# PSUM output banks for the wide token block in the MoE experts: one pair held in common across the pre-branch expert, the ranked branches and the general loop

A Trainium2 kernel in Tile, reviewed for correctness before it was run.

## The reference

~~~python
import jax, jax.numpy as jnp
from jax import lax
import numpy as np
D_MODEL = 1024
BATCH = 1
SEQ = 256
DEPTH = 2
MLSTM_HEADS = 4
MLSTM_HEAD_DIM = D_MODEL // MLSTM_HEADS
MLSTM_WIDTH = MLSTM_HEADS * MLSTM_HEAD_DIM
MLSTM_CHUNK = 64
QK_CONV_WIDTH = 4
CONV_WIDTH = D_MODEL
SHORT_CONV_K = 3
D_FF = 3584
N_EXPERTS = 8
TOP_K = 2
N_DENSE = (DEPTH + 1) // 2
N_MOE = DEPTH // 2
ALPHA = (2 * DEPTH) ** 0.25
BETA = (8 * DEPTH) ** -0.25
LN_EPS = 1e-5
SPLIT_SIZES = (2 * MLSTM_WIDTH, MLSTM_WIDTH, MLSTM_WIDTH, MLSTM_HEADS, MLSTM_HEADS,
               CONV_WIDTH, CONV_WIDTH, CONV_WIDTH, D_MODEL, D_MODEL)
PROJ_WIDTH = sum(SPLIT_SIZES)
kernel_name = 'hybrid_mlstm_shortconv_moe_deepnorm'
def _split_points():
    pts, acc = [], 0
    for s in SPLIT_SIZES[:-1]:
        acc += s
        pts.append(acc)
    return pts
def layer_norm(x, g, b):
    xf = x.astype(jnp.float32)
    mu = xf.mean(-1, keepdims=True)
    var = jnp.square(xf - mu).mean(-1, keepdims=True)
    y = (xf - mu) * lax.rsqrt(var + LN_EPS) * g.astype(jnp.float32) + b.astype(jnp.float32)
    return y.astype(x.dtype)
def causal_depthwise_conv(u, w):
    K = w.shape[0]
    return lax.conv_general_dilated(
        u, w[:, None, :].astype(u.dtype), window_strides=(1,), padding=[(K - 1, 0)],
        dimension_numbers=('NWC', 'WIO', 'NWC'), feature_group_count=u.shape[-1])
def mlstm_chunkwise(q, k, v, i_pre, f_pre):
    Bsz, H, S, d = q.shape
    L = MLSTM_CHUNK
    nc = S // L
    f32 = jnp.float32
    lf = jax.nn.log_sigmoid(f_pre.astype(f32))
    li = i_pre.astype(f32)
    def chunks(t):
        t = t.astype(f32).reshape((Bsz, H, nc, L) + t.shape[3:])
        return jnp.moveaxis(t, 2, 0)
    qc, kc, vc, lic = chunks(q), chunks(k), chunks(v), chunks(li)
    bc = jnp.cumsum(chunks(lf), axis=-1)
    mask = jnp.tril(jnp.ones((L, L), dtype=bool))
    def step(carry, xs):
        C, n, m = carry
        qj, kj, vj, bj, lij = xs
        a = bj + m[..., None]
        Dm = bj[..., :, None] - bj[..., None, :] + lij[..., None, :]
        Dm = jnp.where(mask, Dm, -jnp.inf)
        mt = jnp.maximum(a, Dm.max(-1))
        W = jnp.exp(Dm - mt[..., None])
        scores = jnp.einsum('bhtk,bhsk->bhts', qj, kj) * W
        inter = jnp.exp(a - mt)
        num = jnp.einsum('bhts,bhsv->bhtv', scores, vj) \
            + inter[..., None] * jnp.einsum('bhtk,bhkv->bhtv', qj, C)
        den = scores.sum(-1) + inter * jnp.einsum('bhtk,bhk->bht', qj, n)
        h = num / jnp.maximum(jnp.abs(den), jnp.exp(-mt))[..., None]
        bL = bj[..., -1]
        g = bL[..., None] - bj + lij
        m_new = jnp.maximum(bL + m, g.max(-1))
        decay = jnp.exp(bL + m - m_new)
        ws = jnp.exp(g - m_new[..., None])
        kw = kj * ws[..., None]
        C_new = decay[..., None, None] * C + jnp.einsum('bhsk,bhsv->bhkv', kw, vj)
        n_new = decay[..., None] * n + kw.sum(-2)
        return (C_new, n_new, m_new), h
    init = (jnp.zeros((Bsz, H, d, d), f32), jnp.zeros((Bsz, H, d), f32), jnp.zeros((Bsz, H), f32))
    _, hs = lax.scan(step, init, (qc, kc, vc, bc, lic))
    return jnp.moveaxis(hs, 0, 2).reshape(Bsz, H, S, d)
def token_mixer(h, w_in, b_gates, conv_qk, hn_gain, conv_short, w_out):
    Bsz, S, _ = h.shape
    H, Dh, W = MLSTM_HEADS, MLSTM_HEAD_DIM, MLSTM_WIDTH
    p = h @ w_in
    qk, v, o, ig, fg, cb, cc, cx, ga, gb = jnp.split(p, _split_points(), axis=-1)
    qk = jax.nn.silu(causal_depthwise_conv(qk, conv_qk))
    q, k = jnp.split(qk, 2, axis=-1)
    heads = lambda t: t.reshape(Bsz, S, H, Dh).transpose(0, 2, 1, 3)
    i_pre = (ig + b_gates[:H]).transpose(0, 2, 1)
    f_pre = (fg + b_gates[H:]).transpose(0, 2, 1)
    hm = mlstm_chunkwise(heads(q), heads(k) * (Dh ** -0.5), heads(v), i_pre, f_pre)
    hm = hm.transpose(0, 2, 1, 3)
    mu = hm.mean(-1, keepdims=True)
    var = jnp.square(hm - mu).mean(-1, keepdims=True)
    hm = (hm - mu) * lax.rsqrt(var + LN_EPS) * hn_gain.reshape(H, Dh).astype(jnp.float32)
    y_a = jax.nn.sigmoid(o) * hm.reshape(Bsz, S, W).astype(h.dtype)
    y_b = cb * causal_depthwise_conv(cc * cx, conv_short)
    merged = jax.nn.sigmoid(ga) * y_a + jax.nn.sigmoid(gb) * y_b
    return merged @ w_out
def swiglu(h, w13, w2):
    a, b = jnp.split(h @ w13, 2, axis=-1)
    return (jax.nn.silu(a) * b) @ w2
def moe_ffn(h, w_router, w13, w2):
    Bsz, S, D = h.shape
    t = h.reshape(Bsz * S, D)
    logits = (t @ w_router).astype(jnp.float32)
    top_v, top_i = lax.top_k(logits, TOP_K)
    probs = jax.nn.softmax(top_v, axis=-1)
    gates = (jax.nn.one_hot(top_i, N_EXPERTS, dtype=jnp.float32) * probs[..., None]).sum(-2)
    out = jnp.zeros_like(t)
    for e in range(N_EXPERTS):
        out = out + gates[:, e, None].astype(t.dtype) * swiglu(t, w13[e], w2[e])
    return out.reshape(Bsz, S, D)
def setup_inputs(seed: int = 0) -> dict:
    key = jax.random.key(seed)
    ks = jax.random.split(key, 20)
    f32 = jnp.float32
    nrm = lambda k, shape, scale: jax.random.normal(k, shape, f32) * scale
    D, H, W, Wc = D_MODEL, MLSTM_HEADS, MLSTM_WIDTH, CONV_WIDTH
    b_gates = jnp.concatenate(
        [nrm(ks[5], (DEPTH, H), 0.1),
         jnp.linspace(3.0, 6.0, H, dtype=f32)[None, :] + nrm(ks[6], (DEPTH, H), 0.1)], axis=-1)
    return {
        'x': nrm(ks[0], (BATCH, SEQ, D), 1.0),
        'c': nrm(ks[1], (BATCH, D), 1.0),
        'w_ada': nrm(ks[2], (DEPTH, D, 6 * D), 0.5 * D ** -0.5),
        'b_ada': nrm(ks[3], (DEPTH, 6 * D), 0.02),
        'w_in': nrm(ks[4], (DEPTH, D, PROJ_WIDTH), D ** -0.5),
        'b_gates': b_gates,
        'conv_qk': nrm(ks[7], (DEPTH, QK_CONV_WIDTH, 2 * W), QK_CONV_WIDTH ** -0.5),
        'hn_gain': 1.0 + nrm(ks[8], (DEPTH, W), 0.05),
        'conv_short': nrm(ks[9], (DEPTH, SHORT_CONV_K, Wc), SHORT_CONV_K ** -0.5),
        'w_out': nrm(ks[10], (DEPTH, D, D), BETA * D ** -0.5),
        'ln_g': 1.0 + nrm(ks[11], (DEPTH, 2, D), 0.05),
        'ln_b': nrm(ks[12], (DEPTH, 2, D), 0.02),
        'dense_w13': nrm(ks[13], (N_DENSE, D, 2 * D_FF), D ** -0.5),
        'dense_w2': nrm(ks[14], (N_DENSE, D_FF, D), BETA * D_FF ** -0.5),
        'w_router': nrm(ks[15], (N_MOE, D, N_EXPERTS), D ** -0.5),
        'moe_w13': nrm(ks[16], (N_MOE, N_EXPERTS, D, 2 * D_FF), D ** -0.5),
        'moe_w2': nrm(ks[17], (N_MOE, N_EXPERTS, D_FF, D), BETA * D_FF ** -0.5),
    }
def reference(x, c, w_ada, b_ada, w_in, b_gates, conv_qk, hn_gain, conv_short, w_out,
              ln_g, ln_b, dense_w13, dense_w2, w_router, moe_w13, moe_w2):
    cond = jax.nn.silu(c)
    for l in range(DEPTH):
        mod = (cond @ w_ada[l] + b_ada[l])[:, None, :]
        sh_a, sc_a, g_a, sh_f, sc_f, g_f = jnp.split(mod, 6, axis=-1)
        h = x * (1 + sc_a) + sh_a
        y = token_mixer(h, w_in[l], b_gates[l], conv_qk[l], hn_gain[l], conv_short[l], w_out[l])
        x = layer_norm(ALPHA * x + (1 + g_a) * y, ln_g[l, 0], ln_b[l, 0])
        h = x * (1 + sc_f) + sh_f
        if l % 2 == 0:
            y = swiglu(h, dense_w13[l // 2], dense_w2[l // 2])
        else:
            y = moe_ffn(h, w_router[l // 2], moe_w13[l // 2], moe_w2[l // 2])
        x = layer_norm(ALPHA * x + (1 + g_f) * y, ln_g[l, 1], ln_b[l, 1])
    return x
_drawn_inputs = setup_inputs
def setup_inputs(seed=0):
    import zlib
    import numpy as np
    out = dict(_drawn_inputs(seed))
    spreads = {}
    factors = {'hn_gain': 3.098}
    for name, (base, spread) in spreads.items():
        noise = np.random.default_rng([zlib.crc32(name.encode()), seed]).standard_normal(out[name].shape)
        drawn = base * np.exp(spread * noise) if base else spread * noise
        out[name] = __import__('jax').numpy.asarray(drawn.astype(out[name].dtype))
    for name, factor in factors.items():
        out[name] = (out[name] * factor).astype(out[name].dtype)
    return out
~~~

## The kernel before

This version deadlocked:

~~~text
DeadlockException: Deadlock detected!
Tile bank_43427 (needed by I-43397, BassTileLoopBlock from kernel.py::1202) is waiting for a slot of tag 'bank' (without tag= or offset=, a tile's tag is its name) of pool 'psum' (bufs=8); only 2 of that tag's slots are held (by bank_8211, bank_8212), but this control-flow block can't start until as many are free as its body uses.
If the tiles on a line above must be live at the same time, raise bufs= for their tag or give some of them another tag.
  line 1326, in kernel: with _tile.TileContext(nc) as tc:
~~~

Parts that the change does not touch are left out, as marked.

~~~python
from collections import deque
from contextlib import ExitStack
import concourse.bass as bass
import concourse.tile as tile
from concourse import mybir
from concourse._compat import with_exitstack
from concourse.masks import make_identity
F32 = mybir.dt.float32
F32R = mybir.dt.float32r
BF = mybir.dt.bfloat16
I32 = mybir.dt.int32
AF = mybir.ActivationFunctionType
OP = mybir.AluOpType
AX = mybir.AxisListType
IN_ORDER = {mybir.EngineType.DVE, mybir.EngineType.Activation}
D = 1024
S = 256
H = 4
DH = 256
FF = 3584
NE = 8
KC = D // 128
STEPS = FF // 512
ALPHA = 4.0 ** 0.25
EPS = 1e-5
OFF = 1000.0
NRAW = 4
NRAW_MOE = 7
NHI = 7
NHI_MOE = 5
AHEAD = 4
LAST_PARTS = 8
NR = NE - 1
C_QK, C_V, C_O, C_IG, C_FG = 0, 2048, 3072, 4096, 4100
C_CB, C_CC, C_CX, C_GA, C_GB = 4104, 5128, 6152, 7176, 8200
SH_A, SC_A, G_A, SH_F, SC_F, G_F = range(6)
IN_GROUPS = [C_V, C_V + 512] + [C_QK + g * 512 for g in range(4)] + [
    c0 + h2 * 512 for h2 in range(2) for c0 in (C_CC, C_CX, C_CB, C_GB, C_O, C_GA)]
@with_exitstack
def trunk(ctx: ExitStack, tc: tile.TileContext, x, c, w_ada, b_ada, w_in, w_gates, b_gates, conv_qk,
# ... lines 41 to 43 left out
    V, A, T, G = nc.vector, nc.scalar, nc.tensor, nc.gpsimd
    const = ctx.enter_context(tc.tile_pool(name="const", bufs=1))
    wts = ctx.enter_context(tc.tile_pool(name="wts", bufs=1))
    big = ctx.enter_context(tc.tile_pool(name="big", bufs=6))
    half = ctx.enter_context(tc.tile_pool(name="half", bufs=5))
    rows = ctx.enter_context(tc.tile_pool(name="rows", bufs=1))
    small = ctx.enter_context(tc.tile_pool(name="small", bufs=2))
    before_moe = ctx.enter_context(ExitStack())
    dense = before_moe.enter_context(tc.tile_pool(name="dense", bufs=1))
    psum = ctx.enter_context(tc.tile_pool(name="psum", bufs=8, space=bass.MemoryType.PSUM))
    def bank(shape=(128, 512), name="bank"):
        return psum.tile(list(shape), F32, tag="bank", name=name)
    def t8(name, dt=F32):
        return big.tile([128, KC, S], dt, tag="t8", name=name)
    def tok8(name, dt=F32):
        return big.tile([128, 2, D], dt, tag="t8", name=name)
    def h4(name, dt=F32, shape=(128, 4, S)):
        return half.tile(list(shape), dt, tag="h4", name=name)
# ... lines 62 to 73 left out
    ring("raw", [wts.tile([128, 2048], F32, name=f"raw{i}") for i in range(NRAW)])
    for n in ("hi", "lo"):
        ring(n, [(wts if i < NHI_MOE else dense).tile([128, 1024], F32R, name=f"{n}{i}") for i in range(NHI)])
# ... lines 77 to 117 left out
    def convert_ahead(n, least=0):
        while sum(x[0] is not None for x in made) < n or len(made) < least:
            load_ahead(1)
            if not loaded:
# ... lines 122 to 155 left out
    ident = const.tile([128, 128], F32, name="ident")
    make_identity(nc, ident)
    both = const.tile([128, 64], F32, name="both")
    V.tensor_tensor(both, ident[:, 0:64], ident[:, 64:128], op=OP.add)
    ones = const.tile([128, 128], F32, name="ones")
    V.memset(ones, 1.0)
    neghalf = const.tile([128, 1], F32, name="neghalf")
    V.memset(neghalf, -0.5)
    cT = const.tile([128, 8], F32, name="cT")
    nc.scalar.dma_start(cT, c[0].rearrange("(p j) -> p j", j=8))
    cond = const.tile([128, 8], F32, name="cond")
# ... lines 167 to 169 left out
    def rows_to_cols(t, n, srcs):
        r = small.tile([128, 512], F32, tag="hf", bufs=2, name="prow")[0:n, 0:128]
        for d, src in srcs:
            nc.scalar.dma_start(r[d], src)
        pt = bank()
        T.transpose(pt[:, 0:n], r, ident[0:n, 0:n])
        A.copy(t, pt[:, 0:n])
    badaT = const.tile([128, 96], F32, name="badaT")
    rows_to_cols(badaT, 96, [(slice(0, 96), b_ada.rearrange("l (s p) -> (l s) p", p=128))])
    prm = [const.tile([128, 128], F32, name=f"prm{l}") for l in range(2)]
    bg = const.tile([64, 2], F32, name="bg")
# ... lines 181 to 195 left out
    wr = const.tile([128, KC, NE], F32, name="wr")
# ... lines 197 to 201 left out
    def ada_acc(l, s, hf, accs=None):
        c0 = s * D + hf * 512
        acc = accs or [dense.tile([128, 512], F32, tag=f"acc{i}", bufs=2 - i, name=f"acc{i}") for i in range(2)]
        for jh in range(2):
            raw = load((wada[l][:, (s * 2 + hf) * 2 + jh, :], 4))
            for jj in range(4):
# ... lines 208 to 210 left out
                else:
                    V.scalar_tensor_tensor(a, raw[:, jj], cond[:, j:j + 1], a, op0=OP.mult, op1=OP.add)
        if accs is None:
            V.tensor_tensor(acc[0], acc[0], acc[1], op=OP.add)
            return acc[0:1]
        return accs
    def ada_col(l, s, dst, plus, hf, accs=None):
        acc = ada_acc(l, s, hf, accs)
        def then():
            pt = bank((128, 4, 128))
            for cc in range(4):
                for i, a in enumerate(acc):
# ... lines 223 to 227 left out
    def ada_row(l, s, dst, hf):
# ... lines 229 to 232 left out
        def then():
            pt = bank()
            T.matmul(pt, ones, acc, start=True, stop=True)
            V.scalar_tensor_tensor(d, pt, 1.0, d, op0=OP.add, op1=OP.add)
# ... lines 237 to 246 left out
    def col_tasks(l, s, plus):
        dst = small.tile([128, 8], F32, tag="adac", bufs=4, name="adac")
        tasks.extend([lambda hf=hf: ada_col(l, s, dst, plus, hf) for hf in range(2)])
        return dst
    def row_tasks(l, s):
        dst = (rows if s == G_F else dense).tile([128, D], F32, tag="g1", name="g1")
        tasks.extend([lambda hf=hf: ada_row(l, s, dst, hf) for hf in range(2)])
        return dst
    def rsqrt_eps(dst, var):
        t = small.tile([128, 1], F32, tag="ve", bufs=4, name="ve")
# ... lines 257 to 260 left out
    def mean_rstd(st):
        mv = small.tile([128, 2], F32, tag="mv", name="mv")
        V.bn_aggr(mv, st)
        rstd = small.tile([128, 1], F32, tag="rstd", name="rstd")
        rsqrt_eps(rstd, mv[:, 1:2])
        return mv, rstd
    class Norm:
        def __init__(self, tb, y, xA, g1):
            self.tb, self.y, self.xA, self.g1 = tb, y, xA, g1
            self.r = h4("r", F32, (128, 2, 512))
            self.st = small.tile([128, 2, 6], F32, tag="st", name="st")
# ... lines 272 to 282 left out
    def ln_rows(l, i, scale=None):
# ... lines 284 to 286 left out
        nc.scalar.dma_start(b, bcast(ln_b[l, i], D))
        if scale is not None:
            A.mul(g, g, scale)
            A.mul(b, b, scale)
# ... lines 291 to 297 left out
    def fold(l, i, sc1, sh):
        g, b = lng_col(l, i)
        Gc = small.tile([128, 8], F32, tag="Gc", name="Gc")
        Bc = small.tile([128, 8], F32, tag="Bc", name="Bc")
# ... lines 302 to 305 left out
    def affine_tile(n, m):
        return small.tile([128, 512], F32, tag="hf", bufs=2, name="hf").rearrange("p (a b) -> p a b", a=n)[:, :, 0:m]
# ... lines 308 to 312 left out
    def z_turned(tb, z, q):
        pt = bank((128, 4, 128))
        for cc in range(4):
            ch = q * 4 + cc
# ... lines 317 to 355 left out
    def group_banks():
        return [bank((128, 2, S), name="grp") for _ in range(2)]
    def group_half(out_, hi, lo, kh):
        for k2, (whi, wlo) in enumerate(unit()):
# ... lines 360 to 386 left out
    def gates(mix, l, hi, lo):
# ... lines 388 to 391 left out
        grow = mix.tile([36, S], F32, name="grow")
        G.memset(grow, 0.0)
        gr = mix.tile([128, KC, 8], F32, name="graw")
        nc.scalar.dma_start(gr, w_gates[l])
        for src, dst in ((slice(4, 8), slice(0, 4)), (slice(0, 4), slice(32, 36))):
            A.copy(gst_hi[:, :, dst], gr[:, :, src])
            V.tensor_tensor(gst_lo[:, :, dst], gr[:, :, src], gst_hi[:, :, dst].bitcast(F32), op=OP.subtract)
        pg = bank()
        for k in range(KC):
            T.matmul(pg[:, 0:S], gst_hi[:, k], hi[:, k], start=k == 0, stop=False)
            T.matmul(pg[:, 0:S], gst_hi[:, k], lo[:, k], start=False, stop=False)
            T.matmul(pg[:, 0:S], gst_lo[:, k], hi[:, k], start=False, stop=k == KC - 1)
        f, e, bb, r = (mix.tile([4, S], F32, name=n) for n in ("gf", "ge", "gb", "gr"))
        M = f
# ... lines 406 to 417 left out
        gcol = mix.tile([128, 2, 36], F32, name="gcol")
        def then():
            pc = bank((128, 2, 36))
            for tb in range(2):
                T.transpose(pc[:, tb], grow[:, tb * 128:tb * 128 + 128], ident[0:36, 0:36])
# ... lines 423 to 436 left out
    def head_scores(mix, h, q, k, M, gcol):
        pM = bank()
        T.matmul(pM[:, 0:S], ident[0:H, h:h + 1].to_broadcast([H, 128]), M, start=True, stop=True)
        W = mix.tile([128, 384], F32, tag="W", bufs=2, name="W")
# ... lines 441 to 443 left out
        for d0 in (0, 256):
            G.affine_select(W[:, d0:d0 + 128], W[:, d0:d0 + 128], pattern=[[1, 128]], compare_op=OP.is_ge,
                            fill=0.0, base=0, channel_multiplier=-1)
        ps = bank()
        for c in range(2):
            T.matmul(ps[:, 0:256], k[:, 2 * h + c, 0:128], q[:, 2 * h + c, :], start=c == 0, stop=c == 1)
        for c in range(2):
            T.matmul(ps[:, 256:384], k[:, 2 * h + c, 128:256], q[:, 2 * h + c, 128:256], start=c == 0, stop=c == 1)
        P = mix.tile([128, 384], F32, tag="P", bufs=2, name="P")
        V.scalar_tensor_tensor(P, ps[:, 0:384], DH ** -0.5, W, op0=OP.mult, op1=OP.mult)
        return P
    def head_num(mix, v_ext, h, P, gcol):
        hms = []
        for tb in range(2):
            pn = bank()
            o = pn[:, 0:DH + 1]
            if tb == 0:
# ... lines 461 to 464 left out
            d = mix.tile([128, 2], F32, tag="den", bufs=2, name="den")
# ... lines 466 to 469 left out
            hm = mix.tile([128, DH], F32, tag="hm", bufs=4, name="hm")
            A.activation(hm, pn[:, 0:DH], AF.Copy, scale=d[:, 0:1])
            st = mix.tile([128, 6], F32, tag="hst", bufs=2, name="hst")
            V.bn_stats(st, hm)
            mv = mix.tile([128, 2], F32, tag="hmv", bufs=2, name="hmv")
            V.bn_aggr(mv, st)
            rstd = mix.tile([128, 1], F32, tag="hrs", bufs=2, name="hrs")
# ... lines 477 to 480 left out
    def head_out(h, hms, hmT):
        pt = bank((128, 2, S))
        for tb in range(2):
            for c in range(2):
# ... lines 485 to 487 left out
    def mixer(ctx, l, z, norms, Gc, Bc, xA, g1):
        mix = ctx.enter_context(tc.tile_pool(name=f"mix{l}", bufs=1))
        cpads = [mix.tile([128, 2, S + 3], F32, name=f"cpad{i}") for i in range(2)]
        upads = [mix.tile([128, 2, S + 2], F32, name=f"upad{i}") for i in range(1)]
# ... lines 492 to 495 left out
        v_ext = mix.tile([128, 2, H, DH + 1], F32, name="v_ext")
# ... lines 497 to 503 left out
        qk0 = None
        if norms is None:
            qk0 = group_banks()
            pvs = [[bank((128, 2, DH)) for _ in range(2)] for _ in range(2)]
            for kh in range(2):
                cond_half(kh)
# ... lines 510 to 524 left out
        else:
            pvs = [[], []]
            def v_half(cg, tb, kh, parts):
                if kh == 0:
                    pvs[cg].append(bank((128, 2, DH)))
                for k in range(kh * 4, kh * 4 + 4):
                    v_passes(pvs[cg][tb], tb, k, *parts[k // 2])
                if kh == 1:
                    v_out(pvs[cg][tb], cg, tb)
            parts = tokens_first(norms, z, Gc, Bc, hi, lo, lambda tb, kh, parts: v_half(0, tb, kh, parts))
            xA = xA(z)
            in_order[0] = True
# ... lines 537 to 614 left out
        lead[0] = 0
        y = [[bank() for _ in range(2)] for _ in range(2)]
        for u in range(2):
            for i, hl in enumerate(unit()):
# ... lines 619 to 627 left out
    def ffn(norms, gb, Gc, Bc, l, g1):
# ... lines 629 to 631 left out
        def down(j, ghi, glo):
            if j == 0:
                y.extend([bank() for _ in range(2)] for _ in range(2))
            if j < STEPS - 1:
                for u in range(2):
# ... lines 637 to 642 left out
        def up_tokens():
            s = h4("s", F32, (128, 2, 512))
            pas = {}
            def s_half(c0, tb, kh, parts):
                if kh == 0:
                    pas[tb] = bank()
                pa, ts = pas[tb], slice(tb * 128, tb * 128 + 128)
                for k in range(kh * 4, kh * 4 + 4):
# ... lines 651 to 654 left out
                elif kh == 1:
                    V.tensor_tensor(s[:, tb], pa, s[:, tb], op=OP.mult)
            parts = tokens_first(norms, z, Gc, Bc, hi, lo, lambda tb, kh, parts: s_half(0, tb, kh, parts))
            for tb in range(2):
                for kh in range(2):
                    s_half(FF, tb, kh, parts)
            ghi, glo = h4("g_hi", F32R), h4("g_lo", F32R)
            def then():
                for q in range(2):
                    pt = bank((128, 2, S))
                    for cc in range(2):
                        for tb in range(2):
# ... lines 667 to 693 left out
    def moe(ctx, norms, gb, Gc, Bc, l, g1):
# ... lines 695 to 715 left out
        const = ctx.enter_context(tc.tile_pool(name="mconst", bufs=1))
        small = ctx.enter_context(tc.tile_pool(name="msmall", bufs=2))
        xgs = ctx.enter_context(tc.tile_pool(name="xgs", bufs=1))
        reorder("raw", [xgs.tile([128, 2048], F32, name=f"raw_moe{i}") for i in range(NRAW_MOE - NRAW - 1)]
                + [big.tile([128, 2048], F32, tag="t8", name="raw_big")] + turns["raw"][1])
        iota8 = const.tile([128, 2, NE], F32, name="iota8")
        G.iota(iota8, pattern=[[0, 2], [1, NE]], base=0, channel_multiplier=0, allow_small_or_imprecise_dtypes=True)
        slots = [const.tile([128, 128], F32, name=f"slots{i}") for i in range(4)]
        for i in range(2):
            G.iota(slots[i], pattern=[[1, 128]], base=128 * i - int(OFF), channel_multiplier=0,
                   allow_small_or_imprecise_dtypes=True)
        for i, n in ((2, 64), (3, 32)):
            G.iota(slots[i].rearrange("p (a b) -> p a b", b=n), pattern=[[0, 128 // n], [1, n]], base=-int(OFF),
                   channel_multiplier=0, allow_small_or_imprecise_dtypes=True)
        before = const.tile([128, 128], BF, name="before")
# ... lines 731 to 733 left out
        ones_b = const.tile([128, 128], BF, name="ones_b")
        V.memset(ones_b, 1.0)
        lgT = small.tile([128, S], F32, tag="ss", bufs=4, name="lgT")[0:NE]
        def logits(tb):
            pl, ts = bank(), slice(tb * 128, tb * 128 + 128)
            for k in range(KC):
                T.matmul(pl[0:NE, 0:128], wr[:, k], hf[:, k, ts], start=k == 0, stop=k == KC - 1)
# ... lines 741 to 749 left out
        A.copy(lgT[:, 128:S], pls[1][0:NE, 0:128])
        pt = bank((128, 2, NE))
        for tb in range(2):
            T.transpose(pt[:, tb], lgT[:, tb * 128:tb * 128 + 128], ident[0:NE, 0:NE])
        def r8(name, n=NE, dt=F32):
            return const.tile([128, 2, n], dt, name=name)
# ... lines 756 to 767 left out
        V.tensor_tensor(mask, oh[0], oh[1], op=OP.add)
        pp = bank((128, 3, NE))
        for o, parts in ((2, ((ones_b, 0), (ones_b, 1))), (0, ((before, 0),)), (1, ((ones_b, 0), (before, 1)))):
            for i, (w, tb) in enumerate(parts):
# ... lines 772 to 779 left out
        ints = const.tile([128, NE], I32, name="ints")
        cnt = const.tile([128, NE], F32, name="cnt")
        V.tensor_copy(cnt, pp[:, 2])
        def order():
            key = const.tile([128, NR], F32, name="key")
            V.scalar_tensor_tensor(key, cnt[:, 0:NR], float(NE), iota8[:, 0, 0:NR], op0=OP.mult, op1=OP.subtract)
            above = const.tile([128, NR, NR], F32, name="above")
            V.tensor_tensor(above, key[:, None, :].to_broadcast([128, NR, NR]),
                            key[:, :, None].to_broadcast([128, NR, NR]), op=OP.is_gt)
            rank = const.tile([128, NR], F32, name="rank")
            V.tensor_reduce(rank, above, axis=AX.X, op=OP.add)
            sel_r = const.tile([128, NR, NR], F32, name="sel_r")
            V.tensor_tensor(sel_r, rank[:, None, :].to_broadcast([128, NR, NR]),
                            iota8[:, 0, 0:NR][:, :, None].to_broadcast([128, NR, NR]), op=OP.is_equal)
            def ranked(src, dst):
                t = small.tile([128, NR, NR], F32, tag="rk", bufs=1, name="rk")
                V.tensor_tensor(t, sel_r, src[:, None, 0:NR].to_broadcast([128, NR, NR]), op=OP.mult)
                V.tensor_reduce(dst, t, axis=AX.X, op=OP.add)
            eid = const.tile([128, NR], F32, name="eid")
            ranked(iota8[:, 0], eid)
            V.tensor_copy(ints[:, 0:NR], eid)
            cs = const.tile([128, NR], F32, name="cs")
            ranked(cnt, cs)
            over = const.tile([128, 3], F32, name="over")
            V.tensor_scalar(over[:, 0:1], cnt[:, NR:NE], 128.0, None, op0=OP.is_gt)
            V.tensor_scalar(over[:, 1:2], cs[:, 0:1], 192.0, None, op0=OP.is_gt)
            V.tensor_scalar(over[:, 2:3], cs[:, 1:2], 128.0, None, op0=OP.is_gt)
            most = const.tile([128, 1], F32, name="most")
            V.tensor_reduce(most, over, axis=AX.X, op=OP.max)
            heavy = const.tile([128, 1], F32, name="heavy")
            V.tensor_scalar(heavy, cs[:, 0:1], 128.0, None, op0=OP.is_gt)
            light = const.tile([128, 1], F32, name="light")
            V.tensor_scalar(light, heavy, -1.0, 1.0, op0=OP.mult, op1=OP.add)
            few = const.tile([128, 2], F32, name="few")
# ... lines 814 to 817 left out
            least = const.tile([128, 2], F32, name="least")
# ... lines 819 to 824 left out
            for tb in range(2):
                ranked(pos[:, tb], pos_r[:, tb])
                ranked(gate[:, tb], gate_r[:, tb])
            for dst, src, o0, o6 in ((pos_x, pos_r, -128.0, -64.0), (gate_x, gate_r, 0.0, 0.0)):
                V.tensor_scalar(dst, col(src, 0), o0, heavy, op0=OP.add, op1=OP.mult)
                t = small.tile([128, 2, 1], F32, tag="px", name="px")
# ... lines 831 to 833 left out
        def xset(odd):
            odd %= 2
            if odd not in sets:
                t = (big.tile([128, 2, KC, 128], F32R, tag="t8", name="x_parts1") if odd else
                     xgs.tile([128, 2, KC, 128], F32R, name="x_parts0"))
                sets[odd] = t[:, 0], t[:, 1]
            return sets[odd]
        class Block:
            def __init__(self, hi, lo, place, ready=None):
                self.hi, self.lo, self.place, self.ready = hi, lo, place, ready
                self.tiles, self.side = 128 // hi.shape[-1], lo is None
            def fewer(self, n, slot):
                return Block(self.hi[:, :, 0:n], None, (*self.place[0:2], slot), self.ready)
        def narrow(pieces):
            return pieces[0][2] is slots[2]
        def places(blocks, dt):
            Dm = small.tile([128, 2, len(blocks), 128], dt, tag="Dm", bufs=1, name="Dm")
# ... lines 851 to 856 left out
        def gather_z(block, odd):
            Dm, (hi, lo) = places([[block]], F32), xset(odd)
            for c2 in range(KC // 2):
                t = affine_tile(2, 128)
                cs = slice(2 * c2, 2 * c2 + 2)
                for i2 in range(2):
                    ch = 2 * c2 + i2
                    pt = bank((128, 128))
                    for tb in range(2):
                        T.matmul(pt, z[:, tb, ch * 128:ch * 128 + 128], Dm[tb], start=tb == 0, stop=tb == 1)
# ... lines 867 to 869 left out
        def gather(blocks, dsts, spread=True):
# ... lines 871 to 874 left out
            def channel(ch):
                left[0] -= 1
                pt = bank((128, 2, n, 128))
                copy = A.copy if ch % 2 == 0 else V.tensor_copy
                for r in runs:
# ... lines 880 to 885 left out
                for i, d in enumerate(dsts):
# ... lines 887 to 889 left out
                    for o in range(2):
                        copy(d[o][:, ch], pt[:, o, i])
            bits.extend([lambda ch=ch: channel(ch) for ch in range(KC)])
            if not spread:
                bits_left(0)
# ... lines 895 to 901 left out
        def back(block):
            pc, gc, slot = block
            pt = bank()
            for tb in range(2):
                t = small.tile([128, 128], F32, tag="Gt", bufs=1, name="Gt")
                V.tensor_scalar(t, slot, pc[:, tb], gc[:, tb], op0=OP.is_equal, op1=OP.mult)
                T.transpose(pt[:, tb * 128:tb * 128 + 128], t, ident)
            gs = small.tile([128, 1], F32, tag="gs", bufs=4, name="gs")
            V.tensor_reduce(gs, pt[:, 0:S], axis=AX.X, op=OP.add)
            DT = small.tile([128, S], F32, tag="DT", bufs=3, name="DT")
# ... lines 912 to 917 left out
        def activations(b):
            if b.side:
                return small.tile([128, 256], F32, tag="ss", bufs=4, name="ss")[:, 0:512 // b.tiles]
            return small.tile([128, 512], F32, tag="ms", bufs=2, name="ms")
        def over_halves(xs, n, wide, side):
            both_ = len({b.side for b in xs}) > 1
            kept = []
            for i, (whi, wlo, raw) in enumerate(w for _ in range(n) for w in unit(3, both_)):
                kept.append(raw)
                if not xs[0].side:
                    wide(i, whi, wlo)
                elif not both_:
                    side(i, raw)
            if both_:
                for i, raw in enumerate(kept):
                    side(i, raw)
                using.clear()
                convert_ahead(lead[0])
        def up(xs, s):
            first = s is None
            s = [activations(b) for b in xs] if first else s
            srcs = [bank() for _ in xs]
            def wide(k2, whi, wlo):
                for b, src in zip(xs, srcs):
                    for kk in range(0 if b.side else 2):
                        k = k2 * 2 + kk
                        passes(src, b.hi[:, k], b.lo[:, k], whi[:, kk], wlo[:, kk], k == 0, k == KC - 1)
            def side(k2, raw):
                for b, src in zip(xs, srcs):
                    for kk in range(2 if b.side else 0):
                        k = k2 * 2 + kk
                        side_by_side(b, src, b.hi[:, k], raw[:, kk], k == 0, k == KC - 1)
            over_halves(xs, 2, wide, side)
            for src, dst in zip(srcs, s):
                src = src[:, 0:dst.shape[1]]
                if first:
                    A.activation(dst, src, AF.Silu)
                else:
                    V.tensor_tensor(dst, src, dst, op=OP.mult)
            return s
        def turned(xs, s):
            out_ = []
            for b, s_ in zip(xs, s):
                n = s_.shape[1] // 128
                pt = bank((128, n, 128))
                for cc in range(n):
                    T.transpose(pt[:, cc], s_[:, cc * 128:cc * 128 + 128], ident)
                if b.lo is None:
                    ghi, glo = small.tile([128, 2, 128], F32, tag="mg", bufs=3, name="mg")[:, 0:n], None
                    A.copy(ghi, pt)
                else:
                    ghi, glo = (small.tile([128, n, 128], F32R, tag=f"mg{p}", bufs=2, name=f"mg_{p}")
                                for p in ("hi", "lo"))
                    split(ghi, glo, pt)
                out_.append((ghi, glo))
            return out_
        def ybanks(xs):
            return [bank() if b.side else [bank(), bank()] for b in xs]
        def down(xs, j, ys, gs_):
            def ends(cc):
                return j == 0 and cc == 0, j == STEPS - 1 and cc == 3
            def a_bit():
                if bits:
                    bits.popleft()()
            def wide(cc, whi, wlo):
                for b, y, (ghi, glo) in zip(xs, ys, gs_):
                    for hf_ in range(0 if b.side else 2):
                        hs = slice(hf_ * 512, hf_ * 512 + 512)
                        passes(y[hf_], ghi[:, cc], glo[:, cc], whi[:, 0, hs], wlo[:, 0, hs], *ends(cc))
                a_bit()
            def side(cc, raw):
                for b, y, (g, _) in zip(xs, ys, gs_):
                    if b.side:
                        n, p = g.shape[1], 128 // b.tiles
                        side_by_side(b, y, g[:, cc % n, cc // n * p:cc // n * p + p], raw[:, 0], *ends(cc))
                if xs[0].side:
                    a_bit()
            over_halves(xs, 2, wide, side)
        def next_ys():
            ys_ring.rotate(1)
            return ys_ring[0]
        def combine(b, y, gs, DT):
            ys = next_ys()
            n = 1024 // b.tiles
            if b.tiles == 4:
                G.memset(ys, 0.0)
            for c in range(2 if b.tiles < 4 else 4):
                cs = slice(c * 512, c * 512 + 512) if b.tiles == 1 else slice(0, n)
                ps = slice(c * 32, c * 32 + 32) if b.tiles == 4 else slice(0, 128)
                src = y[c] if b.tiles == 1 else y[ps, cs]
                dst = ys[ps, c * n // 512, c * n % 512:c * n % 512 + n] if b.tiles == 4 else ys[:, c]
                if b.tiles == 2 and c:
                    continue
                g1_ = {1: g1, 2: g1_parts[:, 0], 4: g1_parts[:, 1]}[b.tiles][ps, cs]
                V.scalar_tensor_tensor(dst, src, gs[ps], g1_, op0=OP.mult, op1=OP.mult)
            def add(tb):
                pos_ = [bank() for _ in range(2)]
                for hf_, po in enumerate(pos_):
                    ps = slice(hf_ * 64, hf_ * 64 + 64) if b.tiles == 2 else slice(0, 128)
                    T.matmul(po, DT[ps, tb * 128:tb * 128 + 128], ys[ps, 0 if b.tiles == 2 else hf_], start=True,
                             stop=True)
                for hf_, po in enumerate(pos_):
                    a = acc[:, tb, hf_ * 512:hf_ * 512 + 512]
                    V.tensor_tensor(a, po, a, op=OP.add)
            bits.extend([lambda tb=tb: add(tb) for tb in range(2)])
        def bits_left(n):
            while len(bits) > n:
                bits.popleft()()
        def last_norm():
# ... lines 1027 to 1030 left out
            for tb in range(2):
                st = small.tile([128, 2, 6], F32, tag="fst", name="fst")
# ... lines 1033 to 1081 left out
        def run(parts, at):
# ... lines 1083 to 1087 left out
            for ex, j, what in parts:
                if what == "down" and any(e is ex and i == j for e, i, _ in behind_):
                    turn_all()
                part(ex, j, what)
# ... lines 1092 to 1100 left out
            bits_left(0)
        x_last = [gather_z((col(pos, last), col(gate, last), slots[0]), 0)]
        convert_ahead(NHI_MOE)
        lead[0] = NHI_MOE
        order_.close()
        V.tensor_tensor(e2, m[1], m[0], op=OP.subtract)
        A.activation(e2, e2, AF.Exp)
        V.tensor_scalar(p[1], e2, 1.0, None, op0=OP.add)
        V.reciprocal(p[0], p[1])
        V.tensor_tensor(p[1], e2, p[0], op=OP.mult)
        for i in range(2):
            V.tensor_tensor(oh[i], oh[i], p[i].to_broadcast([128, 2, NE]), op=OP.mult)
        V.tensor_tensor(gate, oh[0], oh[1], op=OP.add)
        gate0 = r8("gate0")
        V.tensor_copy(gate0, gate)
        order()
        hhi, hlo = tok8("h_hi", F32R), tok8("h_lo", F32R)
        for tb in range(2):
            for q in range(2):
                pt = bank((128, 4, 128))
                for cc in range(4):
                    T.transpose(pt[:, cc], hf[:, q * 4 + cc, tb * 128:tb * 128 + 128], ident)
                ds = slice(q * 512, q * 512 + 512)
                split(hhi[:, tb, ds], hlo[:, tb, ds], pt.rearrange("p a b -> p (a b)"))
        acc = residual(z, *gb)
        regs = [nc.values_load(ints[0:1, r:r + 1], engines=[mybir.EngineType.SP], min_val=0, max_val=last)
                for r in range(NR)]
        w_r = [(dyn(moe_w13, r), dyn(moe_w2, r)) for r in regs]
        def ranked_block(r):
            return col(pos_r, r), col(gate_r, r), slots[0]
        def first_and_last():
            return gather([[ranked_block(0)], [(pos_x, gate_x, slots[2]), (*ranked_block(NR - 1)[0:2], slots[2])]],
                          [xset(1), x_pair])
        x_pair = h4("x_pair", F32, (128, KC, 128))
        g1_parts = h4("g1_parts", F32, (128, 2, 512))
        ys_ring = deque(h4("ys", F32, (128, 2, 512)) for _ in range(2))
        for t in ys_ring:
            G.memset(t[:, 0, 0:1], 0.0)
        for i, p in ((0, 64), (1, 32)):
            for c in range(128 // p):
                ps, n = slice(c * p, c * p + p), 8 * p
                A.copy(g1_parts[ps, i, 0:n], g1[ps, c * n:c * n + n])
        x_pairs = big.tile([128, 2, KC, 128], F32, tag="t8", name="x_pairs")
        G.memset(x_pairs[:, 0, 0, 0:1], 0.0)
        x_first = []
        e_last = Expert((units_of(moe_w13[last]), units_of(moe_w2[last])), x_last)
        last_parts = parts_of(e_last)
        run(last_parts[0:LAST_PARTS], {(e_last, 1): lambda: x_first.extend(first_and_last())})
        first = [(Expert(w_r[NR - 1], [], "plain"), 0, "up"), last_parts[LAST_PARTS]]
        plan.extend(u for p in first for u in part_units(*p))
        convert_ahead(NHI_MOE)
        load_ahead(2 * NRAW_MOE)
        early = state()
        def rest_of_last():
            restore(early)
            e = Expert(e_last.w, e_last.xs)
            e.ys, e.bk, e.s, e.s_done, e.g = list(e_last.ys), list(e_last.bk), e_last.s, e_last.s_done, e_last.g
            return e
        def ranked(x_0, x_6, narrow):
            e7 = rest_of_last()
            xs = [x_0] + [[] for _ in range(NR - 2)] + [x_6]
            ex = [Expert(w, x, "plain" if r >= NR - narrow else "split") for r, (w, x) in enumerate(zip(w_r, xs))]
            ex[0].kind = "both" if len(x_0) > 1 else "split"
            heavy_ = parts_of(e7, *ex[:NR - narrow])[LAST_PARTS:]
            light_ = parts_of(*ex[:NR - narrow - 1:-1])
            cost = [3 if len(e.xs) == 2 else 1 for e, _, _ in heavy_]
            end = sum(cost) if narrow > 1 else sum(c for c, p in zip(cost, heavy_) if p[0] in (e7, ex[0]))
            order__, done, i = [], 0, 0
            for n, p in enumerate(light_):
                order__.append(p)
                while (p[2] == "down" or not n) and i < len(heavy_) and done * (len(light_) - 4) <= end * n:
                    order__.append(heavy_[i])
                    done, i = done + cost[i], i + 1
            order__ += heavy_[i:]
            assert [p[1:] for p in order__[0:2]] == [p[1:] for p in first] and order__[0][0] is ex[-1]
            def fetch(blocks, rs, dsts):
                got = gather([[(*ranked_block(r)[0:2], slots[2 if r >= NR - narrow else 0]) for r in b]
                              for b in blocks], dsts)
                for r, x in zip(rs, got):
                    ex[r].xs.append(x)
            at = {(ex[r], 2): lambda r=r: fetch([[r + 1]], [r + 1], [xset(r)]) for r in range(NR - narrow - 1)}
            rs = list(range(NR - 2, NR - narrow - 1, -1))
            if rs:
                at[ex[-1], 2] = lambda: fetch([rs[i:i + 2] for i in range(0, len(rs), 2)], rs,
                                              [x_pairs[:, i] for i in range(len(rs) // 2)])
            lead[0] = NHI_MOE
            plan.extend(u for p in order__[len(first):] for u in part_units(*p))
            run(order__, at)
            assert not plan and not made and not loaded
            last_norm()
        def general():
            e7 = rest_of_last()
            for q in (plan, loaded, made):
                q.clear()
            parts = parts_of(e7)[LAST_PARTS:]
            plan.extend(u for p in parts for u in part_units(*p))
            run(parts, {})
            lead[0] = 0
            ctr = const.tile([128, 1], F32, name="ctr")
            V.memset(ctr, 0.0)
            V.memset(gate0[:, :, last:NE], 0.0)
            with tc.For_i(0, NE, 1) as e:
                one = small.tile([128, 2, NE], F32, tag="one", name="one")
                V.tensor_scalar(one, iota8, ctr, None, op0=OP.is_equal)
                pg = small.tile([128, 3, 2, 1], F32, tag="pg", name="pg")
                for i, src in enumerate((pos, gate0, gate)):
                    t = small.tile([128, 2, NE], F32, tag="one2", name="one2")
                    V.tensor_tensor(t, one, src, op=OP.mult)
                    V.tensor_reduce(pg[:, i], t, axis=AX.X, op=OP.add)
                V.tensor_scalar(ctr, ctr, 1.0, None, op0=OP.add)
                bls = [(pg[:, 0], pg[:, 1 + i], slots[i]) for i in range(2)]
                xs = gather([[bl] for bl in bls], [xset(i) for i in range(2)], False)
                ex = Expert((dyn(moe_w13, e), dyn(moe_w2, e)), xs)
                parts = [(ex, j, p) for j in range(STEPS) for p in ("up a", "up b", "down")]
                plan.extend(u for p in parts for u in part_units(*p))
                for _, j, p in parts:
                    if p == "down":
                        ex.g = turned(xs, ex.s_done)
                    if (j, p) == (STEPS - 1, "down"):
                        ex.bk = [back(bl) for bl in bls]
                    part(ex, j, p)
                bits_left(0)
            last_norm()
        x0, xx, x6 = x_first
        choice = nc.values_load(ints[0:1, NR:NE], min_val=0, max_val=9)
        ways = [lambda: ranked([x0, xx.fewer(32, slots[3])], [x6], 5), lambda: ranked([x0, xx], [x6], 5), lambda: ranked([x0, xx], [x6], 3),
                lambda: ranked([x0, xx], [x6], 1), lambda: ranked([x0], [x6], 3),
                lambda: ranked([x0], [xx, x6], 1), general]
        def choose(n):
            if n == len(ways) - 1:
                ways[n]()
            else:
                with tc.If(choice < n + 1) as cond_:
                    ways[n]()
                with cond_.Else():
                    choose(n + 1)
        choose(0)
    def layer_units(w13, w2, parts=False):
        w13, w2 = units_of(w13), units_of(w2)
        out_ = []
        for j in range(STEPS + 1):
            a, b = (cols(w13, j), cols(w13, STEPS + j)) if j < STEPS else ([], [])
            d = rows_of(w2, j * 2 - 2) if j else []
            out_ += a + d + b if parts else a + b + d
        return out_
    def mixer_units(l):
        win = units_of(w_in[l])
        return [u for group in range(len(IN_GROUPS)) for u in cols(win, group)] + rows_of(units_of(w_out[l]), 0, 4)
    def expect_start(kh):
        us = mixer_units(0)
        plan.extend([us[kh], us[2 + kh], us[4 + kh]])
        if kh == 1:
            plan.extend(us[6:])
            plan.extend(layer_units(dense_w13, dense_w2))
            plan.extend(mixer_units(1))
            plan.extend(layer_units(moe_w13[NE - 1], moe_w2[NE - 1], True)[0:2 * LAST_PARTS])
    sh0, sc0 = (small.tile([128, 8], F32, tag="adac", bufs=4, name="adac") for _ in range(2))
    def cond_half(hf):
        parts = []
        for s, dst, plus in ((SH_A, sh0, 0.0), (SC_A, sc0, 1.0)):
            a = h4("accs", F32, (128, 2, 512))
            parts.append(ada_col(0, s, dst, plus, hf, [a[:, 0], a[:, 1]]))
        for then in parts:
            then()
    def first_residual(z):
# ... lines 1266 to 1269 left out
    for l in range(2):
        if l == 0:
            Gc, Bc, res = sc0, sh0, first_residual
        else:
            z = tok8("z")
            Gc, Bc = fold(0, 1, sc1, sh)
            res = lambda z, gb=gb: residual(z, *gb)
        g1 = row_tasks(l, G_A)
        sh, sc1 = col_tasks(l, SH_F, 0.0), col_tasks(l, SC_F, 1.0)
# ... lines 1279 to 1288 left out
_INS = ['x', 'c', 'w_ada', 'b_ada', 'w_in', 'w_gates', 'b_gates', 'conv_qk', 'hn_gain', 'conv_short', 'w_out', 'ln_g',
# ... lines 1290 to 1308 left out
_OUTS = [((1, 256, 1024), 'float32')]
def kernel(**inputs):
# ... lines 1311 to 1318 left out
    for name in _INS:
        a = _np.ascontiguousarray(inputs[name])
        arrays[f"in_{name}_dram"] = a
        args.append(nc.dram_tensor(f"in_{name}_dram", a.shape, _mybir.dt.from_np(a.dtype), kind="ExternalInput").ap())
    for i, (shape, dtype) in enumerate(_OUTS):
        dt = _mybir.dt.from_np(_np.dtype(dtype))
        args.append(nc.dram_tensor(f"out_{i}_dram", shape, dt, kind="ExternalOutput").ap())
# ... lines 1326 to 1331 left out
~~~

## The change

The first wide block of every expert now accumulates its down projection in one fixed pair of PSUM banks, `ywide`, instead of drawing a fresh pair from the `bank` ring each time. The last expert is already part-way through when the runtime choice is made, so its pair stays occupied through all branches. Letting later experts and the `For_i` body of `general` reuse that pair cuts the number of fresh banks they need. The build should then be able to place the loop, which previously could not start.

~~~diff
--- before.py
+++ after.py
@@ -971,9 +971,9 @@
                     split(ghi, glo, pt)
                 out_.append((ghi, glo))
             return out_
         def ybanks(xs):
-            return [bank() if b.side else [bank(), bank()] for b in xs]
+            return [bank() if b.side else ywide if b is xs[0] else [bank(), bank()] for b in xs]
         def down(xs, j, ys, gs_):
             def ends(cc):
                 return j == 0 and cc == 0, j == STEPS - 1 and cc == 3
             def a_bit():
@@ -1142,8 +1142,9 @@
                 A.copy(g1_parts[ps, i, 0:n], g1[ps, c * n:c * n + n])
         x_pairs = big.tile([128, 2, KC, 128], F32, tag="t8", name="x_pairs")
         G.memset(x_pairs[:, 0, 0, 0:1], 0.0)
         x_first = []
+        ywide = [bank() for _ in range(2)]
         e_last = Expert((units_of(moe_w13[last]), units_of(moe_w2[last])), x_last)
         last_parts = parts_of(e_last)
         run(last_parts[0:LAST_PARTS], {(e_last, 1): lambda: x_first.extend(first_and_last())})
         first = [(Expert(w_r[NR - 1], [], "plain"), 0, "up"), last_parts[LAST_PARTS]]
@@ -1222,9 +1223,10 @@
                 bits_left(0)
             last_norm()
         x0, xx, x6 = x_first
         choice = nc.values_load(ints[0:1, NR:NE], min_val=0, max_val=9)
-        ways = [lambda: ranked([x0, xx.fewer(32, slots[3])], [x6], 5), lambda: ranked([x0, xx], [x6], 5), lambda: ranked([x0, xx], [x6], 3),
+        ways = [lambda: ranked([x0, xx.fewer(32, slots[3])], [x6], 5),
+                lambda: ranked([x0, xx], [x6], 5), lambda: ranked([x0, xx], [x6], 3),
                 lambda: ranked([x0, xx], [x6], 1), lambda: ranked([x0], [x6], 3),
                 lambda: ranked([x0], [xx, x6], 1), general]
         def choose(n):
             if n == len(ways) - 1:
~~~

## The check

The check is the build for the chip, then a run in the instruction-level simulator with its race detector on. The run must end, and the outputs must be finite and agree with the reference within bounds. The ways it can end:

A. it passes
B. a data race: two accesses to the same memory (SBUF, PSUM or DRAM) that nothing orders, a PSUM bank conflict among them
C. a semaphore race: a wait that different increments can meet, or an increment or clear that is not ordered with a wait and can change what the wait sees
D. deadlock or hang: instructions wait on each other for ever, whether the build finds the cycle, the simulator stops, or the run times out
E. NaN or inf turns up in an output or on the way
F. wrong values: finite, but they differ from the reference by more than the check allows
G. a read of memory that was never written or still holds another tile's data, or an access out of bounds
H. the build refuses the kernel: no space, an operand or instruction that the hardware rules do not allow, or a check of the builder such as low-precision accumulation
I. the chip stops the program with an error

## The review, before the run

**Python and shapes.** `ybanks` closes over `ywide`, which is assigned before the first `run(...)`, so the name is bound in time. A tile takes its slot at first write, so the early `bank()` calls hold nothing until the last expert's first `down`. `b.side` is tested first, so narrow blocks still get their single bank. `combine` reads `y[c]` for `tiles == 1`, and `ywide` is a two-entry list like the one it replaces. Safe. The re-wrapped `ways` list is unchanged.

**Reuse of `ywide` between experts.** Expert r+1's down matmul overwrites the pair that expert r's `combine` reads on VectorE. Tile orders the two because they are now accesses to one tile. Accumulation restarts through `ends(cc)`, whose start is `j == 0 and cc == 0`. By the Trainium skill's PSUM page, a first matmul clears the written-bits of its bank over the quadrants written, and each half has its own bank. The deferred `add` bits read `ys` and `DT` in SBUF, not `ywide`.

Only one wide expert should be in its down steps at a time. Light experts have `lo is None`, so they never touch the pair. In the loop, the back edge separates trips. The cost is lost double buffering, not wrong values.

**32-token path.** For `tiles == 4`, `combine` fills four diagonal pieces: rows 32c, columns 256c. It uses `G.memset(ys, 0.0)` first, and `g1_parts[:, 1]` has the matching layout. Consistent.

**Banks in the loop.**
- Before, the body's program-order peak was 4 y banks plus 2 `srcs`, which is 6. Greedy overlap in `gather` can take more.
- The two held tiles in the message are consistent with `e_last.ys`, which the loop body never touched.
- Now the held pair is `ywide`, which the body does use. Its fresh peak is 2 y plus 2 `srcs`, which is 4, against 6 free.
- If the builder counts a used outer tile against the body's supply, this closes. If the body still needs 8 free banks, it does not.

**Other rings that cross the branch.** This is the place of least trust.
- The cut is at `LAST_PARTS = 8`. `layer_units(..., True)` orders units as a, d, b, so the eight parts appear to be a0 b0 a1 d0 b1 a2 d1 b2.
- Step 2 is therefore finished on the up side, but its down part runs after the choice. `rest_of_last` carries `e.s_done` and `e.g` into every branch.
- So either the turned activations (`tag=f"mg{p}", bufs=2`) or the untransposed ones (`tag="ms", bufs=2`) are written before the `If` and read in all branches. The y pair was still held inside `general` after its last use there. The same lifetime leaves one of the two slots of that tag occupied.
- The loop body has two wide blocks, both gathered into `xset` pairs. `activations` takes two `ms` tiles per step.
- `turned` takes two `mghi` and two `mglo`. All are live together, because `wide(cc, ...)` walks both blocks inside each `cc`.
- The demand is 2, the free count is 1, and nothing inside the loop can release the outer tile.
- The ranked branches survive because each expert there has at most one wide block.
- The old message named only `bank`, the earlier need in body order. A block that stops at its first missing tag would hide this second shortage.
- The change raises no `bufs=` for `ms`, `mghi` or `mglo`, and gives the last expert no tags of its own.
- `DT` (bufs=3) and `gs` (bufs=4) hold at most one outer tile against two needed, so they fit.

**Races, semaphores, rules.** All synchronisation is Tile's. No manual semaphore is touched. Operand rules and PSUM shapes are unchanged by the edit. Numerics are unchanged: same passes, same order per expert.

**What remains open.** The body of `run`, which decides whether `s` or `g` crosses the branch, is partly not shown. Either choice leads to a two-slot ring. If the tool's earlier report listed every short tag, the suspicion would be wrong and the build would go through.

Chances: A 29%, B 2%, C 1%, D 58%, E 1%, F 4%, G 2%, H 2%, I 1%.

Forecast: D.

## The result

The version deadlocked.

~~~text
DeadlockException: Deadlock detected!
Tile mg_hi_43582 (needed by I-43349, BassTileLoopBlock from kernel.py::1203) is waiting for a slot of tag 'mghi' of pool 'msmall' (bufs=2); only 1 of that tag's slots is held (by mg_hi_8447), but this control-flow block can't start until as many are free as its body uses.
If the tiles on a line above must be live at the same time, raise bufs= for their tag or give some of them another tag.
  line 1328, in kernel: with _tile.TileContext(nc) as tc:
~~~

## The repair

A later version passed the same check. Against the failing version:

~~~diff
--- before.py
+++ after.py
@@ -23,19 +23,19 @@
 STEPS = FF // 512
 ALPHA = 4.0 ** 0.25
 EPS = 1e-5
 OFF = 1000.0
 NRAW = 4
 NRAW_MOE = 7
 NHI = 7
 NHI_MOE = 5
 AHEAD = 4
-LAST_PARTS = 8
+LAST_STEPS = 2
 NR = NE - 1
 C_QK, C_V, C_O, C_IG, C_FG = 0, 2048, 3072, 4096, 4100
 C_CB, C_CC, C_CX, C_GA, C_GB = 4104, 5128, 6152, 7176, 8200
 SH_A, SC_A, G_A, SH_F, SC_F, G_F = range(6)
 IN_GROUPS = [C_V, C_V + 512] + [C_QK + g * 512 for g in range(4)] + [
     c0 + h2 * 512 for h2 in range(2) for c0 in (C_CC, C_CX, C_CB, C_GB, C_O, C_GA)]
 @with_exitstack
 def trunk(ctx: ExitStack, tc: tile.TileContext, x, c, w_ada, b_ada, w_in, w_gates, b_gates, conv_qk,
           hn_gain, conv_short, w_out, ln_g, ln_b, dense_w13, dense_w2, w_router, moe_w13,
@@ -1063,20 +1063,20 @@
             if what in ("up", "up a"):
                 ex.s = up(ex.xs, None)
             if what in ("up", "up b"):
                 ex.s_done = up(ex.xs, ex.s)
         def part_units(ex, j, what):
             w13, w2 = ex.w
             return ((cols(w13, j, ex.kind) if what in ("up", "up a") else [])
                     + (cols(w13, STEPS + j, ex.kind) if what in ("up", "up b") else [])
                     + (rows_of(w2, j * 2, 2, ex.kind) if what == "down" else []))
-        def parts_of(*exs):
-            steps = [(ex, j) for ex in exs for j in range(STEPS)]
+        def parts_of(*runs):
+            steps = [(ex, j) for ex, j0, j1 in runs for j in range(j0, j1)]
             out_ = []
             for i, (ex, j) in enumerate(steps):
                 ups = ["up"] if ex.kind == "plain" else ["up a", "up b"]
                 out_.append((ex, j, ups[0]))
                 if i:
                     out_.append((*steps[i - 1], "down"))
                 out_ += [(ex, j, p) for p in ups[1:]]
             return out_ + [(*steps[-1], "down")]
         def run(parts, at):
@@ -1139,39 +1139,38 @@
         for i, p in ((0, 64), (1, 32)):
             for c in range(128 // p):
                 ps, n = slice(c * p, c * p + p), 8 * p
                 A.copy(g1_parts[ps, i, 0:n], g1[ps, c * n:c * n + n])
         x_pairs = big.tile([128, 2, KC, 128], F32, tag="t8", name="x_pairs")
         G.memset(x_pairs[:, 0, 0, 0:1], 0.0)
         x_first = []
         ywide = [bank() for _ in range(2)]
         e_last = Expert((units_of(moe_w13[last]), units_of(moe_w2[last])), x_last)
-        last_parts = parts_of(e_last)
-        run(last_parts[0:LAST_PARTS], {(e_last, 1): lambda: x_first.extend(first_and_last())})
-        first = [(Expert(w_r[NR - 1], [], "plain"), 0, "up"), last_parts[LAST_PARTS]]
+        run(parts_of((e_last, 0, LAST_STEPS)), {(e_last, 0): lambda: x_first.extend(first_and_last())})
+        first = [(Expert(w_r[NR - 1], [], "plain"), 0, "up"), (e_last, LAST_STEPS, "up a")]
         plan.extend(u for p in first for u in part_units(*p))
         convert_ahead(NHI_MOE)
         load_ahead(2 * NRAW_MOE)
         early = state()
         def rest_of_last():
             restore(early)
             e = Expert(e_last.w, e_last.xs)
-            e.ys, e.bk, e.s, e.s_done, e.g = list(e_last.ys), list(e_last.bk), e_last.s, e_last.s_done, e_last.g
-            return e
+            e.ys = list(e_last.ys)
+            return e, LAST_STEPS, STEPS
         def ranked(x_0, x_6, narrow):
             e7 = rest_of_last()
             xs = [x_0] + [[] for _ in range(NR - 2)] + [x_6]
             ex = [Expert(w, x, "plain" if r >= NR - narrow else "split") for r, (w, x) in enumerate(zip(w_r, xs))]
             ex[0].kind = "both" if len(x_0) > 1 else "split"
-            heavy_ = parts_of(e7, *ex[:NR - narrow])[LAST_PARTS:]
-            light_ = parts_of(*ex[:NR - narrow - 1:-1])
+            heavy_ = parts_of(e7, *((e, 0, STEPS) for e in ex[:NR - narrow]))
+            light_ = parts_of(*((e, 0, STEPS) for e in ex[:NR - narrow - 1:-1]))
             cost = [3 if len(e.xs) == 2 else 1 for e, _, _ in heavy_]
-            end = sum(cost) if narrow > 1 else sum(c for c, p in zip(cost, heavy_) if p[0] in (e7, ex[0]))
+            end = sum(cost) if narrow > 1 else sum(c for c, p in zip(cost, heavy_) if p[0] in (e7[0], ex[0]))
             order__, done, i = [], 0, 0
             for n, p in enumerate(light_):
                 order__.append(p)
                 while (p[2] == "down" or not n) and i < len(heavy_) and done * (len(light_) - 4) <= end * n:
                     order__.append(heavy_[i])
                     done, i = done + cost[i], i + 1
             order__ += heavy_[i:]
             assert [p[1:] for p in order__[0:2]] == [p[1:] for p in first] and order__[0][0] is ex[-1]
             def fetch(blocks, rs, dsts):
@@ -1187,19 +1186,19 @@
             lead[0] = NHI_MOE
             plan.extend(u for p in order__[len(first):] for u in part_units(*p))
             run(order__, at)
             assert not plan and not made and not loaded
             last_norm()
         def general():
             e7 = rest_of_last()
             for q in (plan, loaded, made):
                 q.clear()
-            parts = parts_of(e7)[LAST_PARTS:]
+            parts = parts_of(e7)
             plan.extend(u for p in parts for u in part_units(*p))
             run(parts, {})
             lead[0] = 0
             ctr = const.tile([128, 1], F32, name="ctr")
             V.memset(ctr, 0.0)
             V.memset(gate0[:, :, last:NE], 0.0)
             with tc.For_i(0, NE, 1) as e:
                 one = small.tile([128, 2, NE], F32, tag="one", name="one")
                 V.tensor_scalar(one, iota8, ctr, None, op0=OP.is_equal)
@@ -1231,37 +1230,37 @@
         def choose(n):
             if n == len(ways) - 1:
                 ways[n]()
             else:
                 with tc.If(choice < n + 1) as cond_:
                     ways[n]()
                 with cond_.Else():
                     choose(n + 1)
         choose(0)
-    def layer_units(w13, w2, parts=False):
+    def layer_units(w13, w2, parts=0):
         w13, w2 = units_of(w13), units_of(w2)
-        out_ = []
-        for j in range(STEPS + 1):
-            a, b = (cols(w13, j), cols(w13, STEPS + j)) if j < STEPS else ([], [])
+        out_, n = [], parts or STEPS
+        for j in range(n + 1):
+            a, b = (cols(w13, j), cols(w13, STEPS + j)) if j < n else ([], [])
             d = rows_of(w2, j * 2 - 2) if j else []
             out_ += a + d + b if parts else a + b + d
         return out_
     def mixer_units(l):
         win = units_of(w_in[l])
         return [u for group in range(len(IN_GROUPS)) for u in cols(win, group)] + rows_of(units_of(w_out[l]), 0, 4)
     def expect_start(kh):
         us = mixer_units(0)
         plan.extend([us[kh], us[2 + kh], us[4 + kh]])
         if kh == 1:
             plan.extend(us[6:])
             plan.extend(layer_units(dense_w13, dense_w2))
             plan.extend(mixer_units(1))
-            plan.extend(layer_units(moe_w13[NE - 1], moe_w2[NE - 1], True)[0:2 * LAST_PARTS])
+            plan.extend(layer_units(moe_w13[NE - 1], moe_w2[NE - 1], LAST_STEPS))
     sh0, sc0 = (small.tile([128, 8], F32, tag="adac", bufs=4, name="adac") for _ in range(2))
     def cond_half(hf):
         parts = []
         for s, dst, plus in ((SH_A, sh0, 0.0), (SC_A, sc0, 1.0)):
             a = h4("accs", F32, (128, 2, 512))
             parts.append(ada_col(0, s, dst, plus, hf, [a[:, 0], a[:, 1]]))
         for then in parts:
             then()
     def first_residual(z):
~~~

## Which parts matter

Each of these was run through the same check:

- only the part of the repair at lines 1196 to 1196 (from `parts = parts_of(e7)[LAST_PARTS:]`) of the failing version: deadlocked, as before

## Why

**The fault.** The PSUM shortage is no longer reported, but an SBUF ring that crosses the same branch point has the same shortage. No changed line gave that ring room.

**The holder, in code order.**
- `run(last_parts[0:LAST_PARTS], ...)` executes part of the last expert before the choice, with `LAST_PARTS = 8`.
- `parts_of`, printed in the repair's diff, gives these first eight parts: 0 up a, 0 up b, 1 up a, 0 down, 1 up b, 2 up a, 1 down, 2 up b.
- Step 2's up parts are therefore done, while its down part lies beyond the cut.
- `rest_of_last` carries what that down needs into every branch: `e.g`, among `e.ys, e.bk, e.s, e.s_done, e.g`.
- `e.g` comes from `turned`, which allocates `tag=f"mg{p}", bufs=2`. The last expert has one wide block, so one `mghi` tile is alive across `choose(0)`. The message names it as `mg_hi_8447`.

**The waiter.** It comes later: `with tc.For_i(0, NE, 1) as e:` in `general`, the last alternative. This is line 1203, counting from the hunk header of the repair. Its body gathers two wide blocks, and `turned(xs, ex.s_done)` makes two `mghi` tiles. Both are live together, because `wide` reads both inside each `cc`.

**The arithmetic.** Two slots are needed, two exist and one is held, so one is free. The message says the block cannot start "until as many are free as its body uses". Nothing inside the loop can free the outer tile, so the build stops.

**Why the holder is still held.** In `general` the step-2 down runs before the loop, so its own read is over by then. The other alternatives also read the tile, however, and the loop sits inside the `If`/`Else` chain. The likely reading is that a tile made outside is released only after all its readers, hence after the chain. The earlier report fits this: the pair `bank_8211` and `bank_8212` was still held there.

The run of line 1196 alone fits too. It makes `general` restart at step 0 but leaves the early cut and the other branches as they were, and it deadlocked. The text of that run's message is not printed.

**What the repair does.** The repair cuts at a step boundary:
- `run(parts_of((e_last, 0, LAST_STEPS)), ...)` yields 0a, 0b, 1a, 0d, 1b, 1d. The run ends on a down, so no turned activations are pending.
- `rest_of_last` then copies only `e.ys`, which is `ywide`. The loop body reuses that pair.
- With no `mghi` tile crossing the branch, two slots are free for two tiles.

This is a cure, because the long lifetime is gone. It does not merely quiet the check.

The range form of `parts_of`, the new slices in `ranked` and `general`, `first`, `e7[0]`, `layer_units` and `expect_start` follow from moving the cut. They keep the parts and the planned weight order in step. The hook's move from `(e_last, 1)` to `(e_last, 0)` is not shown to matter for the deadlock.

**What is not settled.**
- `mglo` has the same demand and lifetime and was probably short as well, but the message names one tag only.
- `mghi` was presumably already short in the version before, since none of those lines changed. That report named only `bank`.
- Raising `bufs` to 3 for both `mg` tags would add one slot each, 2 KiB per partition (512 four-byte elements). This is not run, and whether SBUF has room is not shown.
- `ywide` survives in the passing version with `bufs=8`, so that part of the edit is sound.

## On a chip

Only the build objects: it stops with the exception, so no program exists that could harm a chip. In `general` the held tile's last read comes before the loop, so no value is lost there either. This rests on the tool message and the code.

## The review in hindsight

The review chose D and found the mechanism. The deciding step was to ask which other tiles share the lifetime of the old holder: "The same lifetime leaves one of the two slots of that tag occupied." It followed this with the count "The demand is 2, the free count is 1".

It also read the earlier report correctly. A message that names only `bank` does not show that other tags are sufficient: "would hide this second shortage".

It left open whether `ms` or `mghi`/`mglo` crosses the branch. That turns on lines of `run` that are left out, so it is no fault. The message settles it as `mghi`, which means step 2 had already been turned before the choice. No real flaw stands out.

## What to carry to other kernels

When a deadlock report names one tag for a control-flow block, do not stop after freeing that tag. List every tile made before the block and still read in some branch around it but not used in the block's body, and for each tag compare the slots left with what the block's body uses. A software pipeline cut in mid-step carries its intermediate tiles across the cut, so a two-slot ring that looks double-buffered may have one slot left inside. Cutting where no intermediate is pending removed the shortage here.
